# A change to a kernel

A Trainium2 kernel in Tile. Each change is traced through the code before it is run; then its result is given, and at the end why.

## The inputs

From the reference program:

~~~python
D_MODEL = 1024
BATCH = 1
SEQ = 1024
DEPTH = 1
DEC_BATCH = 8
DEC_SEQ = 8
PAST_LEN = 4096
PAGE_SIZE = 128
CONV_CH = D_MODEL
CONV_WIDTH = 31
N_SLOTS = 8
HEAD_DIM = 64
GROUPS = ((128, 1), (512, 4), (2048, 16))
N_GROUPS = len(GROUPS)
ATT_W = N_SLOTS * HEAD_DIM
QKV_W = N_GROUPS * ATT_W
Q_BLK = 128
ALPHA = (2.0 * DEPTH) ** 0.25
BETA = (8.0 * DEPTH) ** -0.25
LN_EPS = 1e-5
SPLITS = (CONV_CH, CONV_CH, CONV_CH, QKV_W, QKV_W, QKV_W, ATT_W, D_MODEL, D_MODEL)
IN_W = sum(SPLITS)
kernel_name = "gated_conformer_dilated_alibi_deepnorm_step"
_first_inputs = setup_inputs
_narrow_inputs = setup_inputs
~~~

The reference program's inputs, by name, type and shape:

~~~text
x_prompt: float32 [1, 1024, 1024]
x_sample: float32 [8, 8, 1024]
cache_kv_w128: float32 [8, 128, 2, 8, 64]
cache_kv_w512: float32 [8, 512, 2, 8, 64]
cache_kv_w2048: float32 [8, 2048, 2, 8, 64]
state_conv: float32 [8, 30, 1024]
w_in: float32 [1024, 10240]
b_in: float32 [10240]
conv_w: float32 [31, 1024]
conv_b: float32 [1024]
conv_ln_g: float32 [1024]
conv_ln_b: float32 [1024]
w_a: float32 [1024, 1024]
w_b: float32 [512, 1024]
w_out: float32 [1024, 1024]
ln_g: float32 [1024]
ln_b: float32 [1024]
~~~

## The kernel

This version passes the check below. Parts that the changes do not touch are left out, as marked.

~~~python
from contextlib import ExitStack
import numpy as np
import concourse.bass as bass
from concourse import mybir
from concourse._compat import with_exitstack
F32 = mybir.dt.float32
F32R = mybir.dt.float32r
AF = mybir.ActivationFunctionType
ALU = mybir.AluOpType
AX = mybir.AxisListType
PSUM = bass.MemoryType.PSUM
DRAM = bass.MemoryType.DRAM
P = 128
D = 1024
KT = D // P
NP_ = 1024
NS = 64
NT = NP_ + NS
CHUNKS = ((0, 384), (384, 352), (736, 352))
GROUPS = ((128, 1), (512, 4), (2048, 16))
ALPHA = 2.0 ** 0.25
EPS = 1e-5
NEG = -1e30
F_AVAL, F_AGATE, F_ZA, F_Q, F_K, F_V, F_ZB, F_GA, F_GB = 0, 8, 16, 24, 36, 48, 60, 64, 72
TCKW = {"schedule_with_timeline_sim": True}
HP = 1500
LP = -800
BURSTS = (((0, 1), (2, 3), (4, 5), (6, 7)), ((0, 1, 2, 3), (4, 5), (6, 7)), ((0, 1, 2, 3), (4, 5, 6, 7)))
SYNC = mybir.DependencyInfo(mybir.DependencyClass.Sync, mybir.DependencyReason.DATA)
V_SLOTS = (14, 15, 16, 17, 19, 21, 22, 23)
B_CONV = (2, 4, 6, 8, 11)
W_CONV = ((5,), (6,), (7,), ())
@with_exitstack
def trunk_kernel(ctx, tc, I, O):
    nc = tc.nc
    sync, act, dve, pool, pe = nc.sync, nc.scalar, nc.vector, nc.gpsimd, nc.tensor
    const = ctx.enter_context(tc.tile_pool(name="const", bufs=1))
    xs = ctx.enter_context(tc.tile_pool(name="xs", bufs=1))
    wp = ctx.enter_context(tc.tile_pool(name="wp", bufs=2))
    sp = ctx.enter_context(tc.tile_pool(name="sp", bufs=1))
    hp = ctx.enter_context(tc.tile_pool(name="hp", bufs=1))
    tiny = ctx.enter_context(tc.tile_pool(name="tiny", bufs=2))
    psm = ctx.enter_context(tc.tile_pool(name="psm", bufs=1, space=PSUM))
    dram = ctx.enter_context(tc.tile_pool(name="dram", bufs=1, space=DRAM))
    uid = [0]
    def nm(s):
        uid[0] += 1
        return f"{s}_{uid[0]}"
    def slot(i, shape, dt=F32, n="s"):
        return sp.tile(shape, dt, tag=f"S{i}", name=nm(n))
    def xslot(i, shape, dt=F32R, n="x"):
        return xs.tile(shape, dt, tag=f"X{i}", name=nm(n))
    def half(tag, shape, bufs, dt=F32):
        return hp.tile(shape, dt, tag=tag, bufs=bufs, name=nm(tag))
    def mm_ps():
        return psm.tile([P, 512], F32, tag="mm", bufs=3, name=nm("mm"))
    def s_ps():
        return psm.tile([P, 2, 512], F32, tag="S", bufs=1, name=nm("S"))
    def pt_ps():
        return psm.tile([P, 512], F32, tag="PT", bufs=2, name=nm("PT"))
    def o_ps():
        return psm.tile([P, 512], F32, tag="O", bufs=1, name=nm("O"))
    ones = const.tile([P, P], F32, name="ones")
    pool.memset(ones, 1.0 / D)
    warm = mm_ps()
    for i in range(9):
        pe.matmul(warm[:, :P], ones, ones, start=True, stop=True)
    raw_first = wp.tile([P, D], F32, tag="raw", name=nm("raw"))
    xraw = [[None] * KT for _ in CHUNKS]
    def x_load(ci, k0, kn, i):
        cn = CHUNKS[ci][1]
        t = slot(i, [P, kn, cn], n="xraw")
        sync.dma_start(out=t, in_=I[f"x{ci}"][:, k0:k0 + kn])
        for k in range(kn):
            xraw[ci][k0 + k] = t[:, k]
    for q in range(4):
        w = slice(q * 256, (q + 1) * 256)
        sync.dma_start(out=raw_first[:, w], in_=I["w_in"][F_Q][:, w])
        x_load(0, 2 * q, 2, 8 + q)
    raw_second = wp.tile([P, D], F32, tag="raw", name=nm("raw"))
    for q in range(2):
        w = slice(q * 512, (q + 1) * 512)
        sync.dma_start(out=raw_second[:, w], in_=I["w_in"][F_K][:, w])
    for ci, slots in ((1, (12, 13, 14)), (2, (15, 4, 5))):
        for j, i in enumerate(slots):
            x_load(ci, 3 * j, min(3, KT - 3 * j), i)
    xhi = [xslot(k, [P, NT]) for k in range(KT)]
    xlo = [xslot(8 + k, [P, NT]) for k in range(KT)]
    def split(dst_hi, dst_lo, src):
        h = act.activation(out=dst_hi, in_=src, func=AF.Copy)
        dve.tensor_tensor(out=dst_lo, in0=src, in1=dst_hi.bitcast(F32), op=ALU.subtract)
        return h
    def cload(name, shape):
        t = const.tile(shape, F32, name=nm(name))
        sync.dma_start(out=t, in_=I[name])
        return t
    def load_w(src, n, raw=None, parts=1):
        if raw is None:
            raw = wp.tile([P, D], F32, tag="raw", name=nm("raw"))
            sync.dma_start(out=raw[:, :n], in_=src)
        hi = wp.tile([P, D], F32R, tag="hi", name=nm("hi"))
        lo = wp.tile([P, D], F32R, tag="lo", name=nm("lo"))
        with tc.high_priority(HP):
            for i in range(0, n, n // parts):
                s = split(hi[:, i:i + n // parts], lo[:, i:i + n // parts], raw[:, i:i + n // parts])
            pace(s)
        return hi, lo
    copies = []
    for g, step in ((2, 255), (1, 252), (0, 120)):
        W = GROUPS[g][0]
        for b in range(8):
            for r in range(0, W - 8, step):
                copies.append((O[f"nb{g}"][b, r:r + step], I[f"cache{g}"][b, r + 8:r + 8 + step]))
    credit = [0.0, 0.0]
    def pace(ins):
        credit[0] += credit[1]
        while credit[0] >= 1.0 and copies:
            credit[0] -= 1.0
            dst, src = copies.pop(0)
            with tc.issue_after(ins.ins):
                act.dma_start(out=dst, in_=src)
    w0 = load_w(None, D, raw_first, parts=4)
    for ci, (c0, cn) in enumerate(CHUNKS):
        if ci == 1:
            w1 = load_w(None, D, raw_second, parts=2)
        for k in range(KT):
            split(xhi[k][:, c0:c0 + cn], xlo[k][:, c0:c0 + cn], xraw[ci][k])
    b_sb = cload("b_in", [P, 80])
    ident = cload("ident", [P, P])
# ... lines 130 to 135 left out
    eps = const.tile([P, 1], F32, name="eps")
    pool.memset(eps, EPS)
    bq8 = const.tile([P, 12], F32, name="bq8")
    dve.tensor_scalar(out=bq8, in0=b_sb[:, F_Q:F_Q + 12], scalar1=0.125, scalar2=None, op0=ALU.mult)
    done = [None]
    def proj_chunk(parts, c0, cn):
        ps = mm_ps()
        ops = []
        for hi, lo, xh, xl in parts:
            for k in range(len(xh)):
                w = slice(k * P, (k + 1) * P)
                x = slice(c0, c0 + cn)
                ops += [(hi[:, w], xh[k][:, x]), (hi[:, w], xl[k][:, x]), (lo[:, w], xh[k][:, x])]
        for i, (a, b) in enumerate(ops):
            done[0] = pe.matmul(ps[:, :cn], a, b, start=(i == 0), stop=(i == len(ops) - 1))
        return ps[:, :cn]
    def proj(parts, evac):
        for ci, (c0, cn) in enumerate(CHUNKS):
            evac(ci, c0, cn, proj_chunk(parts, c0, cn))
    def in_proj(f, evac, w=None):
        hi, lo = w or load_w(I["w_in"][f], D)
        proj([(hi, lo, xhi, xlo)], evac)
    def to_tile(dst, f, d, q=False):
        bias = bq8[:, f - F_Q:f - F_Q + 1] if q else b_sb[:, f:f + 1]
        def ev(ci, c0, cn, ps):
            n = min(cn, NP_ - c0)
            parts = [(dst[:, :NP_].rearrange("p (r i) -> p r i", r=d)[:, :, c0 // d:(c0 + n) // d],
                      ps[:, :n].rearrange("p (i r) -> p r i", r=d))]
            if d == 1:
                parts = [(dst[:, c0:c0 + cn], ps)]
            elif n < cn:
                parts.append((dst[:, NP_:], ps[:, n:]))
            for o, i in parts:
                act.activation(out=o, in_=i, func=AF.Identity, bias=bias, scale=0.125 if q else 1.0)
        return ev
    attn = [None] * 4
    keep = [slot(18, [P, NT], n="keep"), None, slot(20, [P, NT], n="keep")]
    qs = keep[0][:, :12 * NS].rearrange("p (g n) -> p g n", g=12)
    vn = [keep[2][:96, 512 * w:512 * w + 512] for w in range(2)]
    usv = []
    qkv_i = [0]
    rot = {}
    def rotate(key, slots):
        i = rot.get(key, 0)
        rot[key] = i + 1
        return slots[i % len(slots)]
    def qtiles(g):
        out = []
        for t in range(8):
            if g == 0:
                q = slice(t * P, (t + 1) * P)
                k = slice(max(t - 1, 0) * P, (t + 1) * P)
                out.append((q, k, 2 if t else 1, [t - 1, t] if t else [t]))
            elif g == 1:
                n, r = divmod(t, 4)
                q = slice(256 * r + P * n, 256 * r + P * (n + 1))
                k = slice(256 * r, 256 * r + P * (n + 1))
                out.append((q, k, 1 + n, [r, 4 + r] if n else [r]))
            else:
                q = slice(t * P, (t + 1) * P)
                out.append((q, q, 1, [t]))
        return out
    vd = dram.tile([3, NP_, 512], F32, name="vd")
    XP = None
    def project_v(g):
        nonlocal XP
        if XP is None:
            XP = slot(10, [P, KT, 2, NS], F32R, n="xp")
            for k in range(KT):
                pool.tensor_copy(out=XP[:, k, 0], in_=xhi[k][:, NP_:])
                pool.tensor_copy(out=XP[:, k, 1], in_=xlo[k][:, NP_:])
        wh, wl = [], []
        for i in range(4):
            raw = wp.tile([P, D], F32, tag="raw", name=nm("raw"))
            sync.dma_start(out=raw, in_=I["w_v"][g, :, i * D:(i + 1) * D])
            hi = slot(V_SLOTS[2 * i], [P, 2, 512], F32R, n="vhi")
            lo = slot(V_SLOTS[2 * i + 1], [P, 2, 512], F32R, n="vlo")
            with tc.high_priority(HP):
                s = split(hi.rearrange("p a b -> p (a b)"), lo.rearrange("p a b -> p (a b)"), raw)
                pace(s)
            wh += [hi[:, j] for j in range(2)]
            wl += [lo[:, j] for j in range(2)]
        vb = slot(11, [P, 512], n="vb")
        sync.dma_start(out=vb, in_=I["b_v"][g:g + 1].to_broadcast([P, 512]))
        n0 = NP_ - min(GROUPS[g][0], NP_)
        for t in range(9):
            ps = mm_ps()
            st = slot(rotate("vst", (12, 13)), [P, 512], n="vst")
            if t < 8:
                c = slice(t * P, (t + 1) * P)
                ops = []
                for k in range(KT):
                    ops += [(xhi[k][:, c], wh[k]), (xhi[k][:, c], wl[k]), (xlo[k][:, c], wh[k])]
                for i, (a, b) in enumerate(ops):
                    pe.matmul(ps, a, b, start=(i == 0), stop=(i == len(ops) - 1))
                dve.tensor_tensor(out=st, in0=ps, in1=vb, op=ALU.add)
                pool.dma_start(out=vd[g, c], in_=st)
                if t * P >= n0:
                    pool.dma_start(out=O[f"vt{g}"][t * P - n0:(t + 1) * P - n0], in_=st)
            else:
                ops = [(XP[:, k].rearrange("p a n -> p (a n)"), w[k]) for k in range(KT) for w in (wh, wl)]
                for i, (a, b) in enumerate(ops):
                    pe.matmul(ps, a, b, start=(i == 0), stop=(i == len(ops) - 1))
                act.activation(out=st[:NS], in_=ps[NS:], func=AF.Copy)
                dve.tensor_tensor(out=st[:NS], in0=ps[:NS], in1=st[:NS], op=ALU.add)
                dve.tensor_tensor(out=st[:NS], in0=st[:NS], in1=vb[:NS], op=ALU.add)
                for w in range(2):
                    pool.tensor_copy(out=vn[w][32 * g:32 * g + 32], in_=st[32 * w:32 * w + 32])
                pool.dma_start(out=O[f"vt{g}"][NP_ - n0:], in_=st[:NS])
    def load_v(f, g):
        vt = slot(rotate("vt", (6, 7)), [P, 8, P], n="vt")
        src = vd[g, :, f * P:(f + 1) * P]
        if g == 0:
            sync.dma_start(out=vt, in_=src.rearrange("(t p) x -> p t x", p=P))
        elif g == 1:
            for n in range(2):
                sync.dma_start(out=vt[:, 4 * n:4 * n + 4],
                               in_=src[512 * n:512 * n + 512].rearrange("(i r) x -> i r x", r=4))
        else:
            d = src.rearrange("(i t b) x -> b i t x", t=8, b=2)
            for b in range(2):
                sync.dma_start(out=vt[64 * b:64 * b + 64], in_=d[b])
        return vt
    pipe = []
    def visit(burst=None):
        with tc.high_priority(700):
            gate = pipe[-1]["exp"] if pipe else None
            if pipe and "pts" not in pipe[-1]:
                transposes(pipe[-1])
            if len(pipe) == 2 or burst is None:
                values(pipe.pop(0), gate)
            if burst:
                scores(burst, gate)
                pipe.append(burst)
    def together(m, gate):
        tc.add_manual_dep(m.ins, gate.ins.name, SYNC, reason="the row starts complete")
    def scores(x, gate):
        un = x["unit"]
        g, q, k, st, tiles = un["g"], un["q"], un["k"], un["st"], un["tiles"]
        off, n = {}, 0
        for t in x["tiles"]:
            off[t] = n
            n += tiles[t][2] * P
        ps = s_ps()
        for t in x["tiles"]:
            qc, kc, nb, _ = tiles[t]
            for h in range(2):
                hs = slice(64 * h, 64 * h + 64)
                m = pe.matmul(ps[:, h, off[t]:off[t] + nb * P], q[hs, qc], k[hs, kc], start=True, stop=True)
                if gate is not None:
                    together(m, gate)
                    gate = None
        pr = half("P", [P, 2, 512], 2)
        for t in x["tiles"]:
            nk = tiles[t][2] * P
            b0 = 0 if g == 2 else 256 - nk
            c = slice(off[t], off[t] + nk)
            for h in range(2):
                dve.tensor_tensor_reduce(out=pr[:, h, c], in0=ps[:, h, c], in1=un["bias"][:, h, b0:b0 + nk],
                                         scale=-1.0, scalar=3e38, op0=ALU.add, op1=ALU.min,
                                         accum_out=st[:, t, h, 0:1])
        blocks = []
        for t in x["tiles"]:
            c = slice(off[t], off[t] + tiles[t][2] * P)
            for h in range(2):
                x["exp"] = act.activation(out=pr[:, h, c], in_=pr[:, h, c], func=AF.Exp, scale=-1.0,
                                          bias=st[:, t, h, 0:1], accum_out=st[:, t, h, 1:2])
                blocks += [(t, h, j, off[t] + j * P) for j in range(tiles[t][2])]
        x["pr"], x["blocks"] = pr, blocks
    def transposes(x):
        blocks = x["blocks"]
        pts = half("PT", [P, 8, P], 2)
        for i0 in range(0, len(blocks), 4):
            part = blocks[i0:i0 + 4]
            pp = pt_ps()
            for i, (t, h, j, c) in enumerate(part):
                m = pe.transpose(pp[:, i * P:(i + 1) * P], x["pr"][:, h, c:c + P], ident)
                if i0 + i == 0:
                    together(m, x["exp"])
            src = pp[:, :len(part) * P]
            dst = pts[:, i0:i0 + len(part)].rearrange("p a b -> p (a b)")
            if i0:
                x["evac"] = act.activation(out=dst, in_=src, func=AF.Copy)
            else:
                dve.tensor_copy(out=dst, in_=src)
        x["pts"] = pts
    def values(x, gate):
        un = x["unit"]
        g, og, vt = un["g"], un["og"], un["vt"]
        place = {b[:3]: i for i, b in enumerate(x["blocks"])}
        first = True
        for t in x["tiles"]:
            _, _, nb, vb = un["tiles"][t]
            if t % 4 == 0:
                un["po"] = o_ps()
            po = un["po"]
            oc = slice((t % 4) * P, (t % 4 + 1) * P)
            for j in range(nb):
                for h in range(2):
                    m = pe.matmul(po[64 * h:64 * h + 64, oc], vt[:, vb[j], 64 * h:64 * h + 64],
                                  x["pts"][:, place[t, h, j]], start=(j == 0), stop=(j == nb - 1))
                    if first:
                        together(m, x["evac"])
                        if gate is not None and gate is not x["exp"]:
                            together(m, gate)
                        first = False
            if t % 4 == 3:
                t4 = t // 4
                if g == 0:
                    dst, src = og[:, 512 * t4:512 * (t4 + 1)], po
                elif g == 1:
                    dst = og[:, 512 * t4:512 * (t4 + 1)].rearrange("p (i r) -> p r i", r=4)
                    src = po.rearrange("p (r i) -> p r i", r=4)
                else:
                    dst = og.rearrange("p (i c) -> p c i", c=16)[:, 8 * t4:8 * t4 + 8]
                    src = po.rearrange("p (c i) -> p c i", c=8)
                if t4:
                    act.activation(out=dst, in_=src, func=AF.Copy)
                else:
                    dve.tensor_copy(out=dst, in_=src)
        if t == 7 and g:
            s2 = un["st"].rearrange("p t h x -> p t (h x)")
            scr = un["scr"]
            if g == 1:
                d = scr.rearrange("(n i r) x -> i n (r x)", n=2, r=4)
                pool.dma_start(out=d, in_=s2.rearrange("p (n r) x -> p n (r x)", n=2))
            else:
                d = scr.rearrange("(i t b) x -> b i t x", t=8, b=2)
                for b in range(2):
                    pool.dma_start(out=d[b], in_=s2[64 * b:64 * b + 64])
    def prompt_attention(f, g, q, k, vt, scr):
        bias = half("bias", [P, 2, 256], 1)
        sync.dma_start(out=bias, in_=I["pbias"][g, f])
        st = tiny.tile([P, 8, 2, 2], F32, tag="st", bufs=4, name=nm("st"))
        og = slot(rotate("O", (8, 9, 10, 11)), [P, NP_], n="og")
        un = {"g": g, "q": q, "k": k, "vt": vt, "scr": scr, "bias": bias, "st": st, "og": og, "tiles": qtiles(g)}
        for b in BURSTS[g]:
            visit({"unit": un, "tiles": b})
        return og, st if g == 0 else scr
    def combine(f, res):
        stn = tiny.tile([P, 3, 8, 4], F32, tag="stn", bufs=1, name=nm("stn"))
        dve.tensor_copy(out=stn[:, 0].rearrange("p t x -> p (t x)"), in_=res[0][1].rearrange("p t h x -> p (t h x)"))
        for g in (1, 2):
            pool.dma_start(out=stn[:, g], in_=res[g][1].rearrange("(t p) x -> p t x", p=P))
        nmax = stn.rearrange("p g t (h x) -> p g t h x", x=2)[:, :, :, :, 0]
        lsum = stn.rearrange("p g t (h x) -> p g t h x", x=2)[:, :, :, :, 1]
        mn = tiny.tile([P, 8, 2], F32, tag="mn", name=nm("mn"))
        e = tiny.tile([P, 3, 8, 2], F32, tag="e", bufs=1, name=nm("e"))
        el = tiny.tile([P, 3, 8, 2], F32, tag="el", bufs=1, name=nm("el"))
        den = tiny.tile([P, 8, 2], F32, tag="den", name=nm("den"))
        w = tiny.tile([P, 3, 2, 8], F32, tag="w", name=nm("w"))
        dve.tensor_tensor(out=mn, in0=nmax[:, 0], in1=nmax[:, 1], op=ALU.min)
        dve.tensor_tensor(out=mn, in0=mn, in1=nmax[:, 2], op=ALU.min)
        for g in range(3):
            dve.tensor_tensor(out=e[:, g], in0=mn, in1=nmax[:, g], op=ALU.subtract)
        ef = e.rearrange("p g t h -> p (g t h)")
        act.activation(out=ef, in_=ef, func=AF.Exp)
        for g in range(3):
            dve.tensor_tensor(out=el[:, g], in0=e[:, g], in1=lsum[:, g], op=ALU.mult)
        dve.tensor_tensor(out=den, in0=el[:, 0], in1=el[:, 1], op=ALU.add)
        dve.tensor_tensor(out=den, in0=den, in1=el[:, 2], op=ALU.add)
        dve.reciprocal(out=den, in_=den)
        for g in range(3):
            dve.tensor_tensor(out=w[:, g].rearrange("p h t -> p t h"), in0=e[:, g], in1=den, op=ALU.mult)
        pw = pt_ps()
        pe.transpose(pw[:48, :P], w.rearrange("p g h t -> p (g h t)"), ident)
        wt = half("PT", [48, P], 2)
        act.activation(out=wt, in_=pw[:48, :P], func=AF.Copy)
        wd = dram.tile([3, 2, NP_], F32, name=nm("wd"))
        pool.dma_start(out=wd.rearrange("g h (t p) -> (g h t) p", p=P), in_=wt)
        at = attn[f]
        for g in range(3):
            wb = slot(rotate("W", (12, 13)), [P, NP_], n="wb")
            for h in range(2):
                pool.dma_start(out=wb[64 * h:64 * h + 64, :], in_=wd[g, h:h + 1, :].to_broadcast([64, NP_]))
            if g == 0:
                dve.tensor_tensor(out=at[:, :NP_], in0=res[g][0], in1=wb, op=ALU.mult)
            else:
                dve.tensor_tensor(out=wb, in0=res[g][0], in1=wb, op=ALU.mult)
                dve.tensor_tensor(out=at[:, :NP_], in0=at[:, :NP_], in1=wb, op=ALU.add)
    PAD = 30
    cvd = dram.tile([8, P, NT], F32, name="cvd")
    def conv_channels(c):
        ub = slot(21 + c % 2, [P, PAD + NP_], n="ub")
        us = usv[c % 3]
        pool.memset(ub[:, :PAD], 0.0)
        sync.dma_start(out=us[:, :, :PAD], in_=I["state_conv"][c])
        wg = load_w(I["w_in"][F_AGATE + c], D)
        wv = load_w(I["w_in"][F_AVAL + c], D)
        b = b_sb[:, F_AVAL + c:F_AVAL + c + 1]
        bg = b_sb[:, F_AGATE + c:F_AGATE + c + 1]
        def spans(c0, cn):
            n = min(cn, NP_ - c0)
            out = [(slice(0, n), ub[:, PAD + c0:PAD + c0 + n], lambda a: a)]
            if n < cn:
                out.append((slice(n, cn), us[:, :, PAD:], lambda a: a.rearrange("p (b t) -> p b t", b=8)))
            return out
        for c0, cn in CHUNKS:
            ps = proj_chunk([(*wg, xhi, xlo)], c0, cn)
            for sl, dst, view in spans(c0, cn):
                act.activation(out=dst, in_=view(ps[:, sl]), func=AF.Sigmoid, bias=bg)
            yield
        for c0, cn in CHUNKS:
            ps = proj_chunk([(*wv, xhi, xlo)], c0, cn)
            for sl, dst, view in spans(c0, cn):
                dve.scalar_tensor_tensor(out=dst, in0=view(ps[:, sl]), scalar=b, in1=dst, op0=ALU.add, op1=ALU.mult)
            if c0 + cn < NT:
                yield
        pool.dma_start(out=O["convp"][c], in_=ub[:, NP_:])
        pool.dma_start(out=O["convs"][c], in_=us[:, :, 8:])
        with tc.high_priority(LP):
            conv(c, ub, us)
        yield
    def conv(c, ub, us):
        acc = slot(23, [P, NT], n="cv")
        accs = acc[:, NP_:].rearrange("p (b t) -> p b t", b=8)
        for j in range(31):
            w = convw[:, c, j:j + 1]
            if j == 0:
                cb = convb[:, c:c + 1]
                dve.tensor_scalar(out=acc[:, :NP_], in0=ub[:, :NP_], scalar1=w, scalar2=cb, op0=ALU.mult, op1=ALU.add)
                dve.tensor_scalar(out=accs, in0=us[:, :, :8], scalar1=w, scalar2=cb, op0=ALU.mult, op1=ALU.add)
            else:
                dve.scalar_tensor_tensor(out=acc[:, :NP_], in0=ub[:, j:j + NP_], scalar=w, in1=acc[:, :NP_],
                                         op0=ALU.mult, op1=ALU.add)
                dve.scalar_tensor_tensor(out=accs, in0=us[:, :, j:j + 8], scalar=w, in1=accs,
                                         op0=ALU.mult, op1=ALU.add)
        pool.dma_start(out=cvd[c], in_=acc)
    snew = dram.tile([3, 8, NS, NS], F32, name="snew")
    def sample_new_scores(f, g, q, k):
        t = half("sb", [NS, 2, NS], 2)
        ps = s_ps()
        for h in range(2):
            hs = slice(64 * h, 64 * h + 64)
            pe.matmul(ps[:NS, h, :NS], q[hs, NP_:], k[hs, NP_:], start=True, stop=True)
        act.activation(out=t, in_=ps[:NS, :, :NS], func=AF.Copy)
        pool.dma_start(out=snew[g, 2 * f:2 * f + 2].rearrange("h q k -> q h k"), in_=t)
    todo = []
    units = [(f, g) for f in range(4) for g in range(3)]
    qk = {}
    def project_qk(u):
        first = w01.pop() if w01 else None
        f, g = units[u]
        i3, d = g * 4 + f, GROUPS[g][1]
        new = [slot(rotate("qkv", (0, 1, 2, 3, 4, 5)), [P, NT], n="qkv") for _ in range(2)]
        evs = [to_tile(new[0], F_Q + i3, d, q=True), to_tile(new[1], F_K + i3, d)]
        if first:
            for c0, cn in CHUNKS:
                for (w, ev) in zip(first, evs):
                    ev(0, c0, cn, proj_chunk([(*w, xhi, xlo)], c0, cn))
        else:
            in_proj(F_Q + i3, evs[0])
            in_proj(F_K + i3, evs[1])
        pool.tensor_copy(out=qs[:, i3, :], in_=new[0][:, NP_:])
        t = new[1]
        dst, n = O[f"kt{g}"][f], min(GROUPS[g][0], NP_)
        if g == 1:
            pool.dma_start(out=dst[:, :n].rearrange("p (r i) -> p r i", r=4),
                           in_=t[:, :NP_].rearrange("p (r i) -> p r i", r=4)[:, :, P:])
            pool.dma_start(out=dst[:, n:], in_=t[:, NP_:])
        else:
            pool.dma_start(out=dst, in_=t[:, NP_ - n:])
        qk[u] = new
    w01 = [(w0, w1)]
    project_qk(0)
    project_qk(1)
    project_v(0)
    credit[1] = 1.7
    for u, (f, g) in enumerate(units):
        if g == 0:
            res = []
        q, k = qk.pop(u)
        sample_new_scores(f, g, q, k)
        scr = None if g == 0 else dram.tile([NP_, 4], F32, name=nm("scr"))
        res.append(prompt_attention(f, g, q, k, load_v(f, g), scr))
        if g == 0 and todo:
            combine(*todo.pop())
        if u + 2 < len(units):
            project_qk(u + 2)
        if u < 2:
            project_v(u + 1)
            if u == 1:
                keep[1] = slot(19, [P, NT], n="keep")
                usv += [keep[i][:, c:c + 304].rearrange("p (b t) -> p b t", b=8)
                        for i, c in ((0, 12 * NS), (1, 0), (1, 304))]
        if u in B_CONV:
            c = B_CONV.index(u)
            for _ in conv_channels(c):
                pass
        if g == 2:
            attn[f] = slot(14 + f, [P, NT], n="attn")
            todo.append((f, res))
    visit()
    visit()
    sbias = slot(6, [P, D], n="sbias")
    sync.dma_start(out=sbias, in_=I["sbias"])
    qf = slot(7, [P, 4, 2, P], n="qf01")
    qf2 = slot(8, [P, 512], n="qf2").rearrange("p (f n) -> p f n", f=4)
    pool.memset(qf, 0.0)
    pool.memset(qf2, 0.0)
    def qfull(g):
        return qf[:, :, g] if g < 2 else qf2
    kvs = [0, 1, 2, 5]
    odt = []
    tiles = []
    for pr in range(4):
        tiles += [[(I["g3k"][pr, f, r2], [P, 2, 512]) for r2 in range(2)] for f in range(4)]
        tiles += [[(I["g2k"][pr, f], [P, 4, 256]) for f in (0, 1)]]
        tiles += [[(I["g2k"][pr, f], [P, 4, 256]) for f in (2, 3)] + [(I["g1k"][pr], [P, 4, 256])]]
        tiles += [[(I["g3v"][pr, j, r2], [P, 2, 512]) for r2 in range(2)] for j in range(4)]
        tiles += [[(I["g2v"][pr, 0, r2], [P, 2, 512]) for r2 in range(2)]]
        tiles += [[(I["g2v"][pr, 1, r2], [P, 2, 512]) for r2 in range(2)] + [(I["g1v"][pr], [P, 2, 512])]]
    loaded = []
    def load_tiles():
        while tiles and sum(len(x) for x, _ in loaded) + len(tiles[0]) <= len(kvs):
            row = []
            for src, shape in tiles.pop(0):
                t = slot(kvs[0], shape, n="kv")
                kvs.append(kvs.pop(0))
                row.append(t)
                m = sync.dma_start(out=t, in_=src)
            loaded.append((row, m))
    def between():
        next(fill, None)
        return tc.issue_after(done[0].ins)
    def sample_visit(body):
        row, landed = loaded.pop(0)
        with between():
            first = body(row)
        tc.add_manual_dep(first.ins, landed.ins.name, SYNC, reason="the row starts complete")
        load_tiles()
    def quad(ps, w, t, start, stop, **kw):
        for r in range(4):
            rr = slice(32 * r, 32 * r + 32)
            m = pe.matmul(ps[rr], w(rr), t(r), start=start, stop=stop, tile_position=(0, rr.start), **kw)
            first = m if r == 0 else first
        return first
    def sample_queries(pr):
        w = pr // 2
        nb = half("bias", [P, 96], 1)
        sync.dma_start(out=nb, in_=I["nbias"][:, pr])
        sn = half("sb", [P, 3, 32], 2)
        for r in range(4):
            for g in range(3):
                sync.dma_start(out=sn[32 * r:32 * r + 32, g],
                               in_=snew[g, :, 16 * pr + r:16 * pr + 16:4, 32 * w:32 * w + 32].rearrange("h j k -> j h k"))
        sn = sn.rearrange("p g k -> p (g k)")
        for g in range(3):
            for h2 in range(2):
                hs = slice(64 * h2, 64 * h2 + 64)
                for f in range(4):
                    pool.tensor_copy(
                        out=qfull(g)[hs, f].rearrange("p (r j h) -> p r j h", r=4, j=4)[:, :, :, 2 * f + h2],
                        in_=qs[hs, g * 4 + f, 16 * pr:16 * pr + 16].rearrange("p (j r) -> p r j", r=4))
        return sn, nb
    def sample_scores(sn, nb):
        ps = s_ps()
        s3, s21 = ps[:, 0], ps[:, 1]
        for f in range(4):
            sample_visit(lambda kt: quad(s3, lambda rr: qfull(2)[:, f, rr], lambda r: kt[r // 2][:, r % 2], f == 0, f == 3))
        def middle(kt):
            ms = [quad(s21[:, :256], lambda rr: qfull(1)[:, f, rr], lambda r: kt[f % 2][:, r], f == 0, f == 3)
                  for f in fs]
            if len(kt) > 2:
                for f in range(4):
                    pe.matmul(s21[:, 256:], qfull(0)[:, f], kt[2][:, f], start=(f == 0), stop=(f == 3))
            return ms[0]
        for fs in ((0, 1), (2, 3)):
            sample_visit(middle)
        s32 = half("P", [P, 2, 512], 2)
        sx = [s32[:, 0], s32[:, 1], sn]
        mx = tiny.tile([P, 8], F32, tag="mx", name=nm("mx"))
        for i, (ps, n, bi) in enumerate(((s3, 512, sbias[:, :512]), (s21, 512, sbias[:, 512:]),
                                         (sn, 96, nb))):
            dve.tensor_tensor_reduce(out=sx[i], in0=ps[:, :n], in1=bi, scale=-1.0, scalar=3e38,
                                     op0=ALU.add, op1=ALU.min, accum_out=mx[:, i:i + 1])
        dve.tensor_reduce(out=mx[:, 3:4], in_=mx[:, 0:3], axis=AX.X, op=ALU.min)
        for i in range(3):
            act.activation(out=sx[i], in_=sx[i], func=AF.Exp, scale=-1.0, bias=mx[:, 3:4],
                           accum_out=mx[:, 4 + i:5 + i])
        dve.tensor_reduce(out=mx[:, 7:8], in_=mx[:, 4:7], axis=AX.X, op=ALU.add)
        dve.reciprocal(out=mx[:, 7:8], in_=mx[:, 7:8])
        return sx, mx
    def sample_values(pr, sx, mx):
        for _ in range(2):
            next(fill, None)
        ptw = half("PT", [P, 2, 4, P], 2)
        pts = [ptw[:, 0], ptw[:, 1]]
        ptn = half("sb", [96, P], 2)
        with between():
            for i in range(2):
                pp = pt_ps()
                for j in range(4):
                    pe.transpose(pp[:, j * P:(j + 1) * P], sx[i][:, j * P:(j + 1) * P], ident)
                dve.tensor_copy(out=pts[i].rearrange("p a b -> p (a b)"), in_=pp)
            pp = pt_ps()
            pe.transpose(pp[:96, :P], sx[2], ident)
            act.activation(out=ptn, in_=pp[:96, :P], func=AF.Copy)
        po = o_ps()
        for j in range(4):
            sample_visit(lambda vt: quad(po, lambda rr: pts[0][:, j, rr], lambda r: vt[r // 2][:, r % 2], j == 0, False,
                                         skip_group_check=True))
        def middle(vt):
            first = quad(po, lambda rr: pts[1][:, b2, rr], lambda r: vt[r // 2][:, r % 2], False, False,
                         skip_group_check=True)
            if b2:
                for i in range(2):
                    pe.matmul(po, pts[1][:, 2 + i], vt[2][:, i], start=False, stop=False, skip_group_check=True)
                pe.matmul(po, ptn, vn[pr // 2], start=False, stop=True, skip_group_check=True)
            return first
# ... lines 646 to 665 left out
    sga = dram.tile([8, P, NT], F32, name="sga")
    sgb = dram.tile([8, P, NT], F32, name="sgb")
    def gated(f, func, i):
        st = slot(i, [P, NT], n="gst")
        def ev(ci, c0, cn, ps):
            act.activation(out=st[:, c0:c0 + cn], in_=ps, func=func, bias=b_sb[:, f:f + 1])
        in_proj(f, ev)
        return st
    def gate_b(f, dst):
        st = slot(rotate("gst", (3, 4)), [P, NT], n="gst")
        hi, lo = load_w(I["w_in"][f], D)
        for c0, cn in CHUNKS:
            act.activation(out=st[:, c0:c0 + cn], in_=proj_chunk([(hi, lo, xhi, xlo)], c0, cn), func=AF.Sigmoid,
                           bias=b_sb[:, f:f + 1])
            if c0 + cn == NT:
                pool.dma_start(out=dst, in_=st)
            yield
    def filling():
        gates = [(F_GB + i, sgb[i]) for i in range(8)] + [(F_GA + i, sga[i]) for i in range(8)]
        for cs in W_CONV:
            for c in cs:
                yield from conv_channels(c)
            for _ in range(4):
                yield from gate_b(*gates.pop(0))
    fill = filling()
    credit[1] = 0.0
# ... lines 692 to 702 left out
    for _ in fill:
        pass
    sample_out()
    credit[1] = 1.25
# ... lines 707 to 711 left out
    def chan_mean(parts):
        tot = slot(0, [P, NT], n="tot")
        dve.tensor_tensor(out=tot, in0=parts[0], in1=parts[1], op=ALU.add)
        for x in parts[2:]:
            dve.tensor_tensor(out=tot, in0=tot, in1=x, op=ALU.add)
        return tot
    tot = chan_mean(cv)
    mean = slot(1, [P, NT], n="mean")
    for c0, cn in CHUNKS:
        ps = o_ps()
# ... lines 722 to 735 left out
    for c0, cn in CHUNKS:
        ps = o_ps()
# ... lines 738 to 742 left out
    def newton(y, v, t):
        dve.tensor_tensor(out=t, in0=y, in1=y, op=ALU.mult)
        dve.tensor_tensor(out=t, in0=t, in1=v, op=ALU.mult)
        dve.tensor_scalar(out=t, in0=t, scalar1=-0.5, scalar2=1.5, op0=ALU.mult, op1=ALU.add)
        dve.tensor_tensor(out=y, in0=y, in1=t, op=ALU.mult)
# ... lines 748 to 753 left out
    for f in range(4):
        hh = slot(hb_slots[2 * f], [P, NT], F32R, n="hbh")
        hl = slot(hb_slots[2 * f + 1], [P, NT], F32R, n="hbl")
        def ev(ci, c0, cn, ps, f=f, hh=hh, hl=hl):
            s = slice(c0, c0 + cn)
            z = half("sb", [P, 384], 2)
            act.activation(out=z[:, :cn], in_=ps, func=AF.Silu, bias=b_sb[:, F_ZB + f:F_ZB + f + 1])
            dve.tensor_tensor(out=z[:, :cn], in0=z[:, :cn], in1=attn[f][:, s], op=ALU.mult)
            split(hh[:, s], hl[:, s], z[:, :cn])
# ... lines 763 to 767 left out
    def ld(tag, src, c0, cn):
        t = half(tag, [P, 384], 2)
        sync.dma_start(out=t[:, :cn], in_=src[:, c0:c0 + cn])
        return t[:, :cn]
    tf = []
    for i in range(8):
        hi, lo = load_w(I["w_b"][i], 512)
        t = slot((0, 1, 2, 3, 16, 17, 4, 5)[i], [P, NT], n="tf")
        sg = [ld(rotate("sg", ("P", "PT")), sgb[i], c0, cn) for c0, cn in CHUNKS]
        def ev(ci, c0, cn, ps, t=t, sg=sg):
            dve.tensor_tensor(out=t[:, c0:c0 + cn], in0=ps, in1=sg[ci], op=ALU.mult)
        proj([(hi, lo, hbh, hbl)], ev)
# ... lines 780 to 786 left out
    for i in range(8):
        hi, lo = load_w(I["w_a"][i], D)
        sg = [ld(rotate("sg", ("P", "PT")), sga[i], c0, cn) for c0, cn in CHUNKS]
        def ev(ci, c0, cn, ps, t=tf[i], sg=sg):
            dve.tensor_tensor(out=sg[ci], in0=ps, in1=sg[ci], op=ALU.mult)
            dve.tensor_tensor(out=t[:, c0:c0 + cn], in0=t[:, c0:c0 + cn], in1=sg[ci], op=ALU.add)
# ... lines 793 to 795 left out
    for k in range(8):
        raw = wp.tile([P, D], F32, tag="raw", name=nm("raw"))
# ... lines 798 to 810 left out
    for i, t in enumerate((0, 1, 2, 3, 8, 4, 5, 6, 7)):
        n = min(P, NT - t * P)
        half_tile, last = n < P, i == 8
        mh = wp.tile([P, 8, P], F32R, tag="hi", name=nm("mh"))
# ... lines 815 to 817 left out
        else:
            ml = wp.tile([P, 8, P], F32R, tag="lo", name=nm("ml"))
            for k in range(8):
                split(mh[:, k], ml[:, k], tf[k][:, t * P:t * P + n])
        xr = wp.tile([P, D], F32, tag="raw", name=nm("xr"))
        sync.dma_start(out=xr[:n], in_=I["x"][t * P:t * P + n])
        r = xslot(8 + i % 2, [P, D], F32, n="r")
        bs = tiny.tile([P, 4, 6], F32, tag="bs", name=nm("bs"))
        for c0, cn in ((0, 512), (512, 256), (768, 256)) if last else ((0, 512), (512, 512)):
# ... lines 827 to 844 left out
        mv = tiny.tile([P, 8], F32, tag="mv", name=nm("mv"))
# ... lines 846 to 876 left out
    row = np.arange(P)
# ... lines 878 to 880 left out
    sb = np.full((P, 1024), NEG, np.float64)
# ... lines 882 to 907 left out
    for i, (c0, cn) in enumerate(CHUNKS):
        z[f"x{i}"] = c(x[c0:c0 + cn].T.reshape(KT, P, cn).transpose(1, 0, 2))
    def wtile(w):
        k, n = w.shape
        return c(w.reshape(k // P, P, n // P, P).transpose(2, 1, 0, 3).reshape(n // P, P, k))
    z["w_in"] = wtile(a["w_in"])
# ... lines 914 to 939 left out
_OUTS = {"y": (NT, D), "convp": (8, P, 30), "convs": (8, P, 8, 30)}
# ... lines 941 to 946 left out
    res = [o["y"][:NP_].reshape(1, NP_, D), o["y"][NP_:].reshape(8, 8, D)]
    kv = []
    for g, (w, _) in enumerate(GROUPS):
# ... lines 950 to 958 left out
    for g, (w, _) in enumerate(GROUPS):
# ... lines 960 to 964 left out
def kernel(**inputs):
# ... lines 966 to 970 left out
    ins = {k: nc.dram_tensor(f"in_{k}_dram", v.shape, mybir.dt.from_np(v.dtype), kind="ExternalInput").ap()
           for k, v in arrays.items()}
    outs = {k: nc.dram_tensor(f"out_{k}_dram", s, F32, kind="ExternalOutput").ap() for k, s in _OUTS.items()}
# ... lines 974 to 979 left out
~~~

## The check

Each version is built for the chip and then run in the instruction-level simulator with its race detector on. The run must end, and the outputs must be finite and agree with the reference within bounds. A version can fail by a data race, a semaphore race, a deadlock, NaN or inf, wrong values, a read of memory that it has not written, or a refusal by the build. The simulator fills memory that was never written with NaN and refuses most reads of bytes that still belong to an earlier tile. Tile gives a tile its slot at its first write; tiles of one tag take their slots in the order in which the code first writes them, while other ready work may be reordered; a deadlock over slots is found when the kernel is built.

## Change 1, to the kernel above

~~~diff
--- before.py
+++ after.py
@@ -28,7 +28,8 @@
 BURSTS = (((0, 1), (2, 3), (4, 5), (6, 7)), ((0, 1, 2, 3), (4, 5), (6, 7)), ((0, 1, 2, 3), (4, 5, 6, 7)))
 SYNC = mybir.DependencyInfo(mybir.DependencyClass.Sync, mybir.DependencyReason.DATA)
 V_SLOTS = (14, 15, 16, 17, 19, 21, 22, 23)
-B_CONV = (2, 4, 6, 8, 11)
+PAIRS = ((5,), (6, 7), (8, 9), (10, 11), ())
+VISITS = (3, 6, 12, 16, 20, 24, 29, 34, 39)
 W_CONV = ((5,), (6,), (7,), ())
 @with_exitstack
 def trunk_kernel(ctx, tc, I, O):
@@ -197,6 +198,7 @@
         return out
     vd = dram.tile([3, NP_, 512], F32, name="vd")
     XP = None
+    ready = set()
     def project_v(g):
         nonlocal XP
         if XP is None:
@@ -227,21 +229,24 @@
                 for k in range(KT):
                     ops += [(xhi[k][:, c], wh[k]), (xhi[k][:, c], wl[k]), (xlo[k][:, c], wh[k])]
                 for i, (a, b) in enumerate(ops):
-                    pe.matmul(ps, a, b, start=(i == 0), stop=(i == len(ops) - 1))
+                    done[0] = pe.matmul(ps, a, b, start=(i == 0), stop=(i == len(ops) - 1))
                 dve.tensor_tensor(out=st, in0=ps, in1=vb, op=ALU.add)
                 pool.dma_start(out=vd[g, c], in_=st)
                 if t * P >= n0:
                     pool.dma_start(out=O[f"vt{g}"][t * P - n0:(t + 1) * P - n0], in_=st)
+                yield
             else:
                 ops = [(XP[:, k].rearrange("p a n -> p (a n)"), w[k]) for k in range(KT) for w in (wh, wl)]
                 for i, (a, b) in enumerate(ops):
-                    pe.matmul(ps, a, b, start=(i == 0), stop=(i == len(ops) - 1))
+                    done[0] = pe.matmul(ps, a, b, start=(i == 0), stop=(i == len(ops) - 1))
                 act.activation(out=st[:NS], in_=ps[NS:], func=AF.Copy)
                 dve.tensor_tensor(out=st[:NS], in0=ps[:NS], in1=st[:NS], op=ALU.add)
                 dve.tensor_tensor(out=st[:NS], in0=st[:NS], in1=vb[:NS], op=ALU.add)
                 for w in range(2):
                     pool.tensor_copy(out=vn[w][32 * g:32 * g + 32], in_=st[32 * w:32 * w + 32])
                 pool.dma_start(out=O[f"vt{g}"][NP_ - n0:], in_=st[:NS])
+                ready.add(("v", g))
+                yield
     def load_v(f, g):
         vt = slot(rotate("vt", (6, 7)), [P, 8, P], n="vt")
         src = vd[g, :, f * P:(f + 1) * P]
@@ -363,15 +368,13 @@
                 d = scr.rearrange("(i t b) x -> b i t x", t=8, b=2)
                 for b in range(2):
                     pool.dma_start(out=d[b], in_=s2[64 * b:64 * b + 64])
-    def prompt_attention(f, g, q, k, vt, scr):
+    def prompt_unit(f, g, q, k, scr):
         bias = half("bias", [P, 2, 256], 1)
         sync.dma_start(out=bias, in_=I["pbias"][g, f])
         st = tiny.tile([P, 8, 2, 2], F32, tag="st", bufs=4, name=nm("st"))
         og = slot(rotate("O", (8, 9, 10, 11)), [P, NP_], n="og")
-        un = {"g": g, "q": q, "k": k, "vt": vt, "scr": scr, "bias": bias, "st": st, "og": og, "tiles": qtiles(g)}
-        for b in BURSTS[g]:
-            visit({"unit": un, "tiles": b})
-        return og, st if g == 0 else scr
+        un = {"g": g, "q": q, "k": k, "scr": scr, "bias": bias, "st": st, "og": og, "tiles": qtiles(g)}
+        return un, (og, st if g == 0 else scr)
     def combine(f, res):
         stn = tiny.tile([P, 3, 8, 4], F32, tag="stn", bufs=1, name=nm("stn"))
         dve.tensor_copy(out=stn[:, 0].rearrange("p t x -> p (t x)"), in_=res[0][1].rearrange("p t h x -> p (t h x)"))
@@ -463,13 +466,13 @@
         pool.dma_start(out=cvd[c], in_=acc)
     snew = dram.tile([3, 8, NS, NS], F32, name="snew")
     def sample_new_scores(f, g, q, k):
-        t = half("sb", [NS, 2, NS], 2)
-        ps = s_ps()
+        t = half("sb", [P, NS], 2)
+        ps = mm_ps()[:, :NS]
         for h in range(2):
             hs = slice(64 * h, 64 * h + 64)
-            pe.matmul(ps[:NS, h, :NS], q[hs, NP_:], k[hs, NP_:], start=True, stop=True)
-        act.activation(out=t, in_=ps[:NS, :, :NS], func=AF.Copy)
-        pool.dma_start(out=snew[g, 2 * f:2 * f + 2].rearrange("h q k -> q h k"), in_=t)
+            pe.matmul(ps[hs], q[hs, NP_:], k[hs, NP_:], start=True, stop=True)
+        act.activation(out=t, in_=ps, func=AF.Copy)
+        pool.dma_start(out=snew[g, 2 * f:2 * f + 2].rearrange("h q k -> (h q) k"), in_=t)
     todo = []
     units = [(f, g) for f in range(4) for g in range(3)]
     qk = {}
@@ -483,9 +486,14 @@
             for c0, cn in CHUNKS:
                 for (w, ev) in zip(first, evs):
                     ev(0, c0, cn, proj_chunk([(*w, xhi, xlo)], c0, cn))
+                    yield
         else:
-            in_proj(F_Q + i3, evs[0])
-            in_proj(F_K + i3, evs[1])
+            for x, ev in zip((F_Q, F_K), evs):
+                w = load_w(I["w_in"][x + i3], D)
+                for ci, (c0, cn) in enumerate(CHUNKS):
+                    ev(ci, c0, cn, proj_chunk([(*w, xhi, xlo)], c0, cn))
+                    if x == F_Q or ci < 2:
+                        yield
         pool.tensor_copy(out=qs[:, i3, :], in_=new[0][:, NP_:])
         t = new[1]
         dst, n = O[f"kt{g}"][f], min(GROUPS[g][0], NP_)
@@ -496,37 +504,60 @@
         else:
             pool.dma_start(out=dst, in_=t[:, NP_ - n:])
         qk[u] = new
+        yield
     w01 = [(w0, w1)]
-    project_qk(0)
-    project_qk(1)
-    project_v(0)
-    credit[1] = 1.7
+    def beside():
+        for g in range(3):
+            yield from project_v(g)
+            if g == 0:
+                credit[1] = 1.7
+            yield from project_qk(2 + g)
+        keep[1] = slot(19, [P, NT], n="keep")
+        usv.extend(keep[i][:, c:c + 304].rearrange("p (b t) -> p b t", b=8) for i, c in ((0, 12 * NS), (1, 0), (1, 304)))
+        for c in range(5):
+            for x in PAIRS[c]:
+                yield from project_qk(x)
+            yield from conv_channels(c)
+    for u in range(2):
+        for _ in project_qk(u):
+            pass
+    fill = beside()
+    steps = 0
+    n = 0
     for u, (f, g) in enumerate(units):
         if g == 0:
             res = []
-        q, k = qk.pop(u)
-        sample_new_scores(f, g, q, k)
-        scr = None if g == 0 else dram.tile([NP_, 4], F32, name=nm("scr"))
-        res.append(prompt_attention(f, g, q, k, load_v(f, g), scr))
-        if g == 0 and todo:
-            combine(*todo.pop())
-        if u + 2 < len(units):
-            project_qk(u + 2)
-        if u < 2:
-            project_v(u + 1)
-            if u == 1:
-                keep[1] = slot(19, [P, NT], n="keep")
-                usv += [keep[i][:, c:c + 304].rearrange("p (b t) -> p b t", b=8)
-                        for i, c in ((0, 12 * NS), (1, 0), (1, 304))]
-        if u in B_CONV:
-            c = B_CONV.index(u)
-            for _ in conv_channels(c):
-                pass
+        for bi, burst in enumerate(BURSTS[g]):
+            n += 1
+            while steps < (VISITS[n - 1] if n <= len(VISITS) else VISITS[-1] + 2.75 * (n - len(VISITS))) or (u not in qk):
+                next(fill, None)
+                steps += 1
+            if bi == 0:
+                q, k = qk[u]
+                scr = None if g == 0 else dram.tile([NP_, 4], F32, name=nm("scr"))
+                un, r = prompt_unit(f, g, q, k, scr)
+                res.append(r)
+            elif bi == 1:
+                while ("v", g) not in ready:
+                    next(fill, None)
+                    steps += 1
+                un["vt"] = load_v(f, g)
+            with tc.issue_after(done[0].ins):
+                visit({"unit": un, "tiles": burst})
+                if bi == 0:
+                    sample_new_scores(f, g, q, k)
+            if todo and g == 0 and bi == 1:
+                combine(*todo.pop())
         if g == 2:
             attn[f] = slot(14 + f, [P, NT], n="attn")
             todo.append((f, res))
-    visit()
-    visit()
+    for _ in range(2):
+        for _ in range(2):
+            next(fill, None)
+        with tc.issue_after(done[0].ins):
+            visit()
+    for _ in fill:
+        pass
     sbias = slot(6, [P, D], n="sbias")
     sync.dma_start(out=sbias, in_=I["sbias"])
     qf = slot(7, [P, 4, 2, P], n="qf01")
~~~

### Trace

1. The hunks in order.
- `B_CONV` gives way to `PAIRS` and `VISITS`; constants only.
- `ready = set()` is added.
- `project_v` becomes a generator, records `done[0]`, and marks `("v", g)`; tags `mm`, S12/S13, `V_SLOTS`, S10, S11.
- `prompt_attention` becomes `prompt_unit`: no `vt`, no visits; tags `bias`, `st`, `og` in S8 to S11.
- `sample_new_scores` moves from PSUM tag `S` to `mm`; `t` becomes [128, 64]; the DMA view changes.
- `project_qk` becomes a generator with six yields; slots S0 to S5.
- The main loop pulls steps from `beside()` before each burst, moves `load_v` to `bi == 1`, moves `combine` to `bi == 1`, and wraps visits in `tc.issue_after(done[0].ins)`.
- The two draining visits are interleaved with `fill`.

2. The new `sample_new_scores`. Before, head h wrote `ps[:NS, h, :NS]`, where `s_ps()` is [P, 2, 512] fp32, so each head had its own 2 KiB bank. Now `ps = mm_ps()[:, :NS]` is one bank. Head 0 reads `q[0:64]`, `k[0:64]` and writes partitions 0 to 63. Head 1 reads `q[64:128]`, `k[64:128]` and writes partitions 64 to 127. The Trainium skill, "TensorE: Matmul & The Clock Gate", says the row position comes from the operands' start partition, so these are row tiles 0 and 64, and such matmuls run concurrently.

3. Are the two writes a bank conflict? The Trainium skill, "PSUM — Partial Sum Buffer", quotes the vendor guide: column tiles may share a bank on disjoint partitions, but different row tiles cannot access the same bank at once, and software must synchronise them. Its measured error is for one bank and one quadrant; here the quadrants differ (0 and 1 against 2 and 3), so the measurement does not cover this case, while the quoted rule is stated per bank. Tile gives two TensorE instructions queue order only, and no `together` edge or reader lies between these two matmuls. In the passing code, `values` shares a bank between heads with both operands at partition 0, the same row tile, and `scores` gives its two row tiles separate banks. This pair is the first to put two row tiles in one bank, with nothing ordering them.

4. Data of that function. Each matmul has `start=True` on its own quadrants, so neither clears the other's bits. `act.activation(out=t, in_=ps)` reads 128 by 64, all written. `"h q k -> (h q) k"` on a [2, 64, 64] contiguous block gives row 64h+q, matching partition 64h+q. The layout is right.

5. Step numbering of `beside()`. `project_v` yields 8+1 = 9 times. `project_qk` yields 3+2+1 = 6. `conv_channels` yields 3+2+1 = 6. So v0 is steps 1–9, qk2 10–15, v1 16–24, qk3 25–30, v2 31–39, qk4 40–45, qk5 46–51, conv0 52–57, qk6 58–63, qk7 64–69, conv1 70–75, qk8 76–81, qk9 82–87, conv2 88–93, qk10 94–99, qk11 100–105, conv3 106–111, conv4 112–117.

6. Visits. Bursts per unit are 4, 3, 2, so 36 in all. Unit 0 is n=1–4: step 3, then 6 raised to 9 by `while ("v", g) not in ready`, then 12, 16. Unit 1 is n=5–7 at 20, 24, 29; v1 is ready at 24. Unit 2 is n=8, 9 at 34, 39; v2 is ready at 39. Later thresholds are 39+2.75(n−9): unit 3 starts at 42, unit 4 at 53, unit 5 at 61, unit 6 at n=19 needs 67 and is raised to 69 by `u not in qk` only if qk6 were missing; qk6 ended at 63, so 67 stands. n=36 needs 114; the tail loops drain the rest.

7. Is `un["vt"]` set before use? In a visit with a burst, `visit` calls `values` only at `len(pipe) == 2`, so the first burst of a unit reaches `values` two visits later, after `bi == 1` has set the key. For g=2 that is the next unit's first visit. All writes to `vd[g]` are traced before `load_v` because `ready.add` follows t=8.

8. The qkv rotation. Unit u uses slot pair u mod 3. qk3 first writes S0 at step 25 (n=7); unit 0 finished its scores at n=4. qk4 starts at 40 after unit 1 (n=7). qk5 starts at 46, traced at n=12 (48); unit 2 ended at n=9. qk6 at 58, n=15 (56) or 16; unit 3 ended n=13. qk7 at 64, n=18 (63.75 gives 64); unit 4 ended n=16. qk8 at 76, n=23 (78); unit 5 ended n=18. qk9 at 82, n=25 (83); unit 6 ended n=22. qk10 at 94, n=29; unit 7 ended n=25. qk11 at 100, n=32 (103); unit 8 ended n=27. Unit 11 starts at n=35 (111), after 105. Every earlier tenant's readers precede the new writer.

9. S10 and S11. `og` rotates 8, 9, 10, 11. Unit 2's `og` is in S10, shared with `XP`, whose last read is v2's t=8 at step 39 (n=9). That `og` is first written in `values` at `t % 4 == 3` of burst n=8, traced at visit n=10, after step 39. `XP` itself is written at step 1. Unit 3's `og` in S11 is first written at n=13 (burst n=11 holds t=3), after `vb` of v2. Closed by that order.

10. `combine` timing. For f=0 it runs after visit n=11, which runs `values` for burst n=9 with t=7, writing `og` and `scr` of unit 2. All inputs are written. Unit 4's `og` reuses S8 at n=17 or so, after `combine` at n=11. `attn[0]` in S14 is first written at n=11, after v2's last read of `vhi`. `wb` in S12/S13 follows the last `vst`. `keep[1]` in S19, `ub` in S21/S22 and `acc` in S23 come after step 45.

11. `issue_after` edges. Each points from visit instructions to an already traced projection matmul, so edges run backwards in program order. `sample_new_scores` takes an `mm` slot after the latest chunk, whose evacuation is traced before each yield; three buffers rotate without a cycle. `bias` has one buffer: the next unit's DMA waits for the previous unit's last reduce, traced earlier. On the sync queue `load_v` waits on `values` two units back, all traced by then. No slot cycle appears.

12. Space. `t` takes 256 bytes per partition under tag `sb`, already sized for [P, 384]. PSUM tags are unchanged at 3+2+2+1 = 8 banks. `sample_values` and `sample_out` are partly left out; `fill` is rebound by `fill = filling()` before them.

13. Weighing. Slots, readiness and layouts close on the traced order. The one open item is step 3: two matmuls from row tiles 0 and 64 write one bank with queue order alone, first at n=1 for unit 0, on every schedule. The doubt is that they touch different quadrants, which a detector working per bank and quadrant would accept. The forecast is a PSUM bank conflict reported as a data race.

Verdict before the run: it fails with a data race (chance of passing: 42 in 100).

### Result

The version passed the check. It also gave the right result on a Trainium2 chip.

## Why change 1 passed

A near version failed with a data race:

~~~text
PsumBankConflict: PSUM bank conflict (core 0): PE WRITE(mm_92_704) and the earlier PE WRITE(mm_92_704) both use PSUM bank 1, partitions 0-31, and nothing orders them: the earlier instruction is PE instruction #374 and engine PE is only synchronized with PE instructions through #321. PSUM collision: two Tensor Engine matmuls from different row tiles (stationary operands at SBUF partitions 0 and 64, tiling mode 64x64) write the same PSUM bank quadrant (partitions 0-63 and 0-63) without ordering. The PE array runs different row tiles of one tiling mode concurrently; on trn2 this is NRT error 1004 (PSUM_COLLISION) at 4 or more fp32 columns per matmul and silently wrong sums at 1-2 columns.
[cut]
~~~

From that version to this one:

~~~diff
--- before.py
+++ after.py
@@ -467,11 +467,11 @@
     snew = dram.tile([3, 8, NS, NS], F32, name="snew")
     def sample_new_scores(f, g, q, k):
-        t = half("sb", [NS, 2, NS], 2)
-        ps = mm_ps()[:NS, :2 * NS].rearrange("p (h n) -> p h n", h=2)
+        t = half("sb", [P, NS], 2)
+        ps = mm_ps()[:, :NS]
         for h in range(2):
             hs = slice(64 * h, 64 * h + 64)
-            pe.matmul(ps[:, h], q[hs, NP_:], k[hs, NP_:], start=True, stop=True)
+            pe.matmul(ps[hs], q[hs, NP_:], k[hs, NP_:], start=True, stop=True)
         act.activation(out=t, in_=ps, func=AF.Copy)
-        pool.dma_start(out=snew[g, 2 * f:2 * f + 2].rearrange("h q k -> q h k"), in_=t)
+        pool.dma_start(out=snew[g, 2 * f:2 * f + 2].rearrange("h q k -> (h q) k"), in_=t)
     todo = []
     units = [(f, g) for f in range(4) for g in range(3)]
~~~

The riskiest place is `sample_new_scores`. The two heads had a bank each in `s_ps()`; the change puts them in one `mm_ps()` bank with only queue order between them. Their operands start at SBUF partitions 0 and 64, two row tiles.

The output slice in `pe.matmul(ps[hs], q[hs, NP_:], k[hs, NP_:], ...)` keeps it right. Head 0 writes partitions 0 to 63 and head 1 writes 64 to 127, so they share no 32-partition quadrant.

The near version cut `mm_ps()[:NS, :2 * NS]` by columns and wrote `ps[:, h]`. Both heads landed on partitions 0 to 63 of one bank. The message reports two writes of `mm_92_704` with "stationary operands at SBUF partitions 0 and 64" into "partitions 0-63 and 0-63", this pair, since the versions differ only in this function.

The rule comes from the message: unordered matmuls from different row tiles of one tiling mode collide when they write the same bank and quadrant. The Trainium skill, "PSUM — Partial Sum Buffer", measured the error at that unit, but also quotes a vendor guide that forbids it for the whole bank, which is wider than the message. The simulator pass does not settle that difference; the chip run gave the right result for this kernel.

The trace in hindsight. Step 3 saw that the quadrants differ, then let "the quoted rule is stated per bank" decide. The forecast assumed, without checking, that the detector works per whole bank. Step 13 named the alternative as "the doubt" and still forecast a race. The page that step 3 cited gives bank and quadrant as the unit of its collision rule and of its measured row-tile error, and `ps[hs]` puts the heads on disjoint quadrants. That favoured a pass, though the vendor quote left real doubt.

Five counts were loose, none changing a finding. In step 1, "six yields" misses the first unit, whose branch with `first` gives 6+1 = 7. In step 6, "raised to 69" has no basis: 69 is where qk7 ends, and qk6 ends at 63. In step 8, "qk11 at 100, n=32 (103)" is wrong: n=31 needs 99.5, so step 100 is traced at n=31, still after unit 8 ended at n=27. Also in step 8, qk6 starts at n=16 (59). In step 10, "n=17 or so" is n=16, still after `combine` at n=11.

To carry over. When a change moves matmuls from different row tiles into one PSUM bank, write down each output's partition range. For row tiles of one tiling mode, sharing a 32-partition quadrant of that bank without ordering is the reported conflict even on disjoint columns, while disjoint quadrants passed here.
